# A change to a kernel

A Trainium2 kernel in Tile. Each change is traced through the code before it is run; then its result is given, and at the end why.

## The inputs

From the reference program:

~~~python
D_MODEL = 1024
BATCH = 1
SEQ = 512
DEPTH = 1
DEC_BATCH = 8
DEC_SEQ = 1
PAST_LEN = 4096
PAGE_SIZE = 128
GM_WIDTH = D_MODEL
GM_GROUPS = 4
GM_GROUP_DIM = GM_WIDTH // GM_GROUPS
GM_CHUNK = 128
RET_HEADS = 4
RET_DK = D_MODEL // RET_HEADS
RET_DV = 2 * RET_DK
RET_QK = RET_HEADS * RET_DK
RET_V = RET_HEADS * RET_DV
RET_CHUNK = 128
ROPE_BASE = 10000.0
D_FF = 4 * D_MODEL
EPS = 1e-6
IN_WIDTH = 2 * GM_WIDTH + 2 * RET_QK + 2 * RET_V + 2 * D_MODEL
SPLITS = [GM_WIDTH, 2 * GM_WIDTH, 2 * GM_WIDTH + RET_QK, 2 * GM_WIDTH + 2 * RET_QK,
          2 * GM_WIDTH + 2 * RET_QK + RET_V, 2 * GM_WIDTH + 2 * RET_QK + 2 * RET_V]
kernel_name = "hybrid_gmlp_retention_decoder_step"
_first_inputs = setup_inputs
_narrow_inputs = setup_inputs
~~~

The reference program's inputs, by name, type and shape:

~~~text
x_prompt: float32 [1, 512, 1024]
x_sample: float32 [8, 1, 1024]
state_ret: float32 [1, 8, 4, 256, 512]
norm_mix_g: float32 [1, 1024]
w_in: float32 [1, 1024, 10240]
b_gate: float32 [1, 2048]
gm_ln_g: float32 [1, 1024]
gm_ln_b: float32 [1, 1024]
gm_w_s: float32 [1, 4, 128, 128]
gm_b_s: float32 [1, 4, 128]
w_proj_gm: float32 [1, 1024, 1024]
w_proj_ret: float32 [1, 2048, 1024]
w_out: float32 [1, 1024, 1024]
norm_ffn_g: float32 [1, 1024]
w_up: float32 [1, 1024, 4096]
w_down: float32 [1, 4096, 1024]
norm_final_g: float32 [1024]
~~~

## The kernel

This version passes the check below. Parts that the changes do not touch are left out, as marked.

~~~python
from contextlib import ExitStack
import numpy as np
import concourse.bass as bass
import concourse.tile as tile
from concourse import mybir
from concourse._compat import with_exitstack
F32 = mybir.dt.float32
R = mybir.dt.float32r
AF = mybir.ActivationFunctionType
ALU = mybir.AluOpType
PSUM = bass.MemoryType.PSUM
DRAM = bass.MemoryType.DRAM
P = 128
DM = 1024
SEQ = 512
NS = 8
HC = 260
NH = 4
DK = 256
DV = 512
FF = 4096
EPS = 1e-6
PAST = 4096
N_WARM = 22
LA = 4
PRODS = ("1", "2", "4", "6", "5", "7", "3")
STEPS = ((4, 1, 1, 1), (2, 2, 2, 1), (2, 2, 3, 0))
WHERE = {"1": (0, 0), "2": (4, 0), "4": (4, 128), "7": ("s", 0), "5": ("s", 1), "6": ("s", 2), "3": ("s", 3)}
OPERAND = {"5": 0, "1": 1, "2": 2, "3": 3, "7": 4, "6": 5, "4": 6}
NC = 8
GAPS = ((7, 7, 1, 12, 9), (7, 4, 5, 3, 4), (7, 3, 3, 5, 11), (8, 5, 14, 4, 7))
U0, V0, Q0, K0, VR0, GR0, GA0, GB0 = 0, 1024, 2048, 3072, 4096, 6144, 8192, 9216
def f32(ap):
    return ap.bitcast(F32)
def ffn_order():
    for b, qs in ((0, "15"), (1, "1"), (0, "23647"), (1, PRODS[1:])):
        for q in qs:
            yield "u", b, q
    for c in range(1, NC):
        for i in range(2):
            b = 2 * c + i
            p, d = [("u", b, q) for q in PRODS], [("d", c - 1, 4 * i + n) for n in range(4)]
            for n, k in enumerate(STEPS[0 if b == 2 else 2 if b == 2 * NC - 1 else 1]):
                yield from p[:k]
                del p[:k]
                yield d[n]
    for m in range(8):
        yield "d", NC - 1, m
def ccols(c):
    return c // 2, (c % 2) * 128
@with_exitstack
def trunk_kernel(ctx: ExitStack, tc: tile.TileContext, t: dict, o: dict):
    nc = tc.nc
    V, S, PE, G = nc.vector, nc.scalar, nc.tensor, nc.gpsimd
    gam = [1.0 - 2.0 ** (-5.0 - h) for h in range(NH)]
    base = ctx.enter_context(tc.tile_pool(name="base", bufs=1))
    ps_mm = ctx.enter_context(tc.tile_pool(name="ps_mm", bufs=2, space=PSUM))
    psx = ExitStack()
    ps_s = psx.enter_context(tc.tile_pool(name="ps_s", bufs=1, space=PSUM))
    ps_x = psx.enter_context(tc.tile_pool(name="ps_x", bufs=2, space=PSUM))
    dram = ctx.enter_context(tc.tile_pool(name="dram", bufs=1, space=DRAM))
    h1_d = dram.tile([8, P, 2 * HC], F32, name="h1_d")
    gb_d = dram.tile([8, P, 2 * HC], F32, name="gb_d")
    row_d = [dram.tile([NS, 1024], F32, name=f"row_d{h}") for h in range(NH)]
    w_in = t["w_in"][0]
    tasks, done = [], set()
    def advance(T):
        try:
            w = next(T[0])
            T[1] = 1 if w is None else w
            return True
        except StopIteration:
            return False
    def spawn(g, now=True):
        T = [g, 1]
        if not now or advance(T):
            tasks.append(T)
    def micro():
        for T in list(tasks):
            if isinstance(T[1], int):
                T[1] -= 1
                if T[1] > 0:
                    continue
            elif not T[1]():
                continue
            if not advance(T):
                tasks.remove(T)
    def has(*keys):
        return lambda: all(k in done for k in keys)
    def until(*keys):
        n = 0
        while not has(*keys)():
            micro()
            n += 1
            assert n < 2000, [k for k in keys if k not in done]
    blocks, halves, sums_of = [], [], set()
    def add_block(src, uses):
        blocks.append(src)
        halves.extend((len(blocks) - 1, k0, c0, label) for label, k0, c0 in uses)
    def add_run(w, c, n, label, i0=0):
        for i in range(0, n, 2):
            add_block(w[:, c + 128 * i:c + 128 * (i + 2)],
                      [(f"{label}{i0 + i + j}", 4 * kh, 128 * j) for j in range(2) for kh in range(2)])
    def add_pb(h):
        for i in range(2):
            add_block(t["w_proj_ret"][0][DV * h:DV * (h + 1), 512 * i:512 * (i + 1)],
                      [(f"pb{h}_{4 * i + j}", 0, 128 * j) for j in range(4)])
    def build_stream():
        add_block(w_in[:, V0:V0 + 256], [(f"v{j}", 4 * kh, 128 * j) for kh in range(2) for j in range(2)])
        add_run(w_in, V0 + 256, 6, "v", 2)
        add_run(w_in, U0, 8, "u")
# ... lines 112 to 126 left out
        for kind, b, q in ffn_order():
            if kind == "u":
                if (kind, b) not in where:
                    where[kind, b] = len(blocks)
                    sums_of.add(len(blocks))
                    blocks.append(t["w_up"][0][:, 256 * b:256 * (b + 1)])
                halves.append((where[kind, b], *WHERE[q], f"up{b}_{q}"))
            else:
                if (kind, b, q // 4) not in where:
                    where[kind, b, q // 4] = len(blocks)
                    blocks.append(t["w_down"][0][512 * b:512 * (b + 1), 512 * (q // 4):512 * (q // 4 + 1)])
                halves.append((where[kind, b, q // 4], 0, 128 * (q % 4), f"dn{b}_{q}"))
    build_stream()
    raw_t, wt, sum_t = {}, {}, {}
    reads = [len({"s1", "s2", "s3", "s4"}) if b in sums_of else 0 for b in range(len(blocks))]
    for b, k0, _, _ in halves:
        reads[b] += k0 != "s"
    st = {"blk": 0, "split": 0, "use": 0, "sums": 0, "wpool": lambda i: (base, LA + 1)}
    def load_to(b, need=0):
        while st["blk"] <= min(b, len(blocks) - 1):
            i = st["blk"]
            src = blocks[i]
            if i >= 3 and reads[i - 3]:
                assert i > need, i
                return
            raw = base.tile([P, src.shape[0] // P, src.shape[1]], F32, tag="raw", bufs=3, name="raw")
            src = src.rearrange("(k p) c -> p k c", p=P)
            raw_t[i] = raw
            st["blk"] += 1
            if i == 0:
                return raw, src
            nc.sync.dma_start(out=raw, in_=src)
    def sums(b):
        while st["sums"]:
            yield
        st["sums"] = 4
        raw = raw_t[b]
        q11, q12, q21, q22 = (raw[:, k:k + 4, c:c + 128] for c in (0, 128) for k in (0, 4))
        z = sum_t[b] = st["spool"].tile([P, 4, 4, 128], F32, tag="sums", name="sums")
# ... lines 166 to 171 left out
    def split(i):
        b, k0, c0, _ = halves[i]
        load_to(b + (2 if i and halves[i - 1][0] == b else 1), b)
        if b in sums_of and b not in sum_t:
            sum_t[b] = None
            spawn(sums(b), now=False)
        pool, bufs = st["wpool"](i)
        wh = pool.tile([P, 4, 128], R, tag="wh", bufs=bufs, name="wh")
        wl = pool.tile([P, 4, 128], R, tag="wl", bufs=bufs, name="wl")
        if k0 == "s":
            yield has(("sum", b, c0))
            src = sum_t[b][:, c0]
        else:
            src = raw_t[b][:, k0:k0 + 4, c0:c0 + 128]
        S.activation(out=wh, in_=src, func=AF.Copy)
        yield
        V.tensor_tensor(out=wl, in0=src, in1=f32(wh), op=ALU.subtract)
        reads[b] -= k0 != "s"
        st["sums"] -= k0 == "s"
        wt[i] = (wh, wl)
    def split_to(n):
        while st["split"] <= min(n, len(halves) - 1):
            spawn(split(st["split"]))
            st["split"] += 1
    def take(label):
        i = st["use"]
        assert halves[i][3] == label, (halves[i], label)
        split_to(i + LA)
        while i not in wt:
            micro()
        st["use"] += 1
        return wt.pop(i)
    def prod(ps, w2, j, k, x2, hhs, first, last):
        (wh, wl), (xh_, xl_) = w2, x2
        for q, (w, x) in enumerate(((wh, xh_), (wh, xl_), (wl, xh_))):
            for hh in hhs:
                PE.matmul(ps[:, hh, :HC], lhsT=w[:, j, :], rhs=x[:, k, hh, :],
                          start=(first and q == 0), stop=(last and q == 2))
    def half(ps, label, x2, k0, first, last, need=None):
        w2 = take(label)
        for j in range(4):
            micro()
            if need is not None:
                until((need, k0 + j))
            prod(ps, w2, j, k0 + j, x2, (0, 1), first and j == 0, last and j == 3)
    def mm_tile():
        return ps_mm.tile([P, 2, 512], F32, tag="mm", name="mm")
    def x_tile():
        return ps_x.tile([P, 4, 128], F32, tag="x", name="xps")
    def item(label, x2, need=None, ps=None):
        ps = mm_tile() if ps is None else ps
        half(ps, label, x2, 0, True, False, need)
        half(ps, label, x2, 4, False, True, need)
        return ps
    def tmp():
        return base.tile([P, 2, HC], F32, tag="tmp", bufs=4, name="tmp")
    def tmp4():
        r = base.tile([P, 2 * HC], F32, tag="m4", bufs=2, name="tmp4")
        return r[:, :512].rearrange("p (a b) -> p a b", a=4)
    def hilo(oh, ol, src):
        S.activation(out=oh, in_=src, func=AF.Copy)
        yield
        V.tensor_tensor(out=ol, in0=src, in1=f32(oh), op=ALU.subtract)
    def flat(z):
        return z.rearrange("p h c -> p (h c)")
    def hs8(z):
        return z.rearrange("p (h s) -> p h s", h=2)
    def halves_of(pt):
        return pt.rearrange("p (h a) b -> p h (a b)", h=2)
    gm = ExitStack()
    xp = ExitStack()
    xpool = xp.enter_context(tc.tile_pool(name="xpool", bufs=1, side="right"))
    gpool = gm.enter_context(tc.tile_pool(name="gpool", bufs=1))
    ident = base.tile([P, P], F32, name="ident")
    xT = gpool.tile([P, 8, 2, HC], F32, tag="gu", name="xT")
    vec = base.tile([P, 40], F32, name="vec")
    raw0, src0 = load_to(0)
    def x_in(a, b):
        nc.sync.dma_start(out=xT[:, a:b], in_=t["xT"][:, a:b])
    def w_in0(a, b):
        nc.sync.dma_start(out=raw0[:, a:b], in_=src0[:, a:b])
# ... lines 253 to 263 left out
    g_mix, g_ffn, b_gate, g_fin = vec[:, 0:8], vec[:, 8:16], vec[:, 16:32], vec[:, 32:40]
    ones = base.tile([P, P], F32, name="ones")
    V.memset(ones, 1.0)
    warm = ones.bitcast(mybir.dt.bfloat16)
    neghalf = base.tile([P, 8], F32, name="neghalf")
    G.memset(neghalf, -0.5)
    S.activation(out=neghalf, in_=neghalf, func=AF.Copy)
    ps_w = ps_s.tile([P, 2, 512], F32, tag="st", name="ps_w")
    for i in range(N_WARM):
        PE.matmul(ps_w[:, i % 2, :256], lhsT=warm[:, :P], rhs=warm, start=True, stop=True)
    xh = xpool.tile([P, 8, 2, HC], R, name="xh")
    xl = xpool.tile([P, 8, 2, HC], R, name="xl")
    X = (xh, xl)
    fw = [(base.tile([P, 4, 128], R, tag="wh", bufs=LA + 1, name="wh"),
           base.tile([P, 4, 128], R, tag="wl", bufs=LA + 1, name="wl")) for _ in range(4)]
    st["split"] = st["use"] = 4
    reads[0] = 0
    def first_split(k0, n):
        for j in range(2):
            wh, wl = fw[2 * (k0 // 4) + j]
            ks = slice(k0 % 4, k0 % 4 + n)
            src = raw0[:, k0:k0 + n, 128 * j:128 * (j + 1)]
            S.activation(out=wh[:, ks], in_=src, func=AF.Copy)
            V.tensor_tensor(out=wl[:, ks], in0=src, in1=f32(wh[:, ks]), op=ALU.subtract)
# ... lines 288 to 290 left out
        S.activation(out=xh[:, k], in_=xT[:, k], func=AF.Copy, scale=g_mix[:, k:k + 1])
        V.scalar_tensor_tensor(out=xl[:, k], in0=xT[:, k], scalar=g_mix[:, k:k + 1], in1=f32(xh[:, k]),
                               op0=ALU.mult, op1=ALU.subtract)
        if k == 0:
            first_split(0, 2)
    cbig = base.tile([P, 544], F32, name="cbig")
# ... lines 297 to 301 left out
    sel = base.tile([P, 8], R, name="sel")
    cosr = xpool.tile([P, 2, HC], F32, name="cosr")
    sinr = xpool.tile([P, 2, HC], F32, name="sinr")
    nc.scalar.dma_start(out=cosr, in_=t["c_cos"])
    nc.scalar.dma_start(out=sinr, in_=t["c_sin"])
    def rsqrt_mean(dst, src, scale, n=P):
        V.tensor_scalar(out=dst, in0=src, scalar1=scale, scalar2=EPS, op0=ALU.mult, op1=ALU.add)
        G.tensor_tensor(out=dst, in0=dst, in1=neghalf[:n, :dst.shape[-1]], op=ALU.pow)
    def bcast_rows(rs, out, lag, banks):
        dg = base.tile([P, 2 * HC], F32, tag="m4", bufs=2, name="dg")
# ... lines 312 to 314 left out
        V.tensor_scalar(out=dg[:NS, 512:520], in0=ident[:NS, :NS], scalar1=rs[:NS, 4:5], scalar2=None, op0=ALU.mult)
        yield lag
        pa, pb = banks()
        PE.matmul(pa, lhsT=ones, rhs=dg[:, :512], start=True, stop=True)
        PE.matmul(pb[:, :8], lhsT=ones[:NS, :], rhs=dg[:NS, 512:520], start=True, stop=True)
        yield 2
        V.tensor_copy(out=out[:, :, 0:256], in_=pa.rearrange("p (h a) -> p h a", h=2))
        V.tensor_copy(out=out[:, :, 256:HC], in_=hs8(pb[:, :8]))
    rb = base.tile([P, 2, HC], F32, tag="rb", name="rb")
    def x_banks():
        return [x_tile().rearrange("p a b -> p (a b)") for _ in range(2)]
    rst = base.tile([P, 5], F32, name="rst")
    def token_rsqrt(pool, sq, key, lag, banks):
        rs = rst
        sqs = pool.tile([P, 8], F32, name="sqs")
        V.memset(rs, 1.0)
        V.tensor_copy(out=hs8(sqs), in_=sq[:, :, 256:HC])
        yield lag[0]
        pt, _ = banks()
        for c in range(4):
            hh, off = ccols(c)
            PE.matmul(pt[:, c:c + 1], lhsT=sq[:, hh, off:off + 128], rhs=ones[:, 0:1], start=True, stop=True)
        PE.matmul(pt[:NS, 4:5], lhsT=sqs, rhs=ones[:, 0:1], start=True, stop=True)
        yield
        V.tensor_copy(out=rs[:, 0:4], in_=pt[:, 0:4])
        V.tensor_copy(out=rs[:NS, 4:5], in_=pt[:NS, 4:5])
        rsqrt_mean(rs, rs, 1.0 / DM)
        yield lag[1]
        yield from bcast_rows(rs, rb, lag[2], banks)
        done.add(key)
    def x_norm():
        sq = gpool.tile([P, 2, HC], F32, tag="sw", name="xsq")
# ... lines 347 to 354 left out
        V.tensor_tensor(out=cosr, in0=cosr, in1=rb, op=ALU.mult)
        V.tensor_tensor(out=sinr, in0=sinr, in1=rb, op=ALU.mult)
        S.activation(out=sel, in_=cbig[:, 536:544], func=AF.Copy)
        V.tensor_tensor(out=kd, in0=kd, in1=rst[:, 0:4].unsqueeze(1).to_broadcast([P, NH, 4]), op=ALU.mult)
    def scaled(ps):
        z = tmp()
        V.tensor_tensor(out=z, in0=ps[:, :, :HC], in1=rb, op=ALU.mult)
        return z
    smpv = gpool.tile([P, 8, 8], F32, name="smpv")
    lng = gpool.tile([P, DM], F32, name="lng")
    lnb = gpool.tile([P, DM], F32, name="lnb")
    bsb = gpool.tile([P, 4, 128], F32, name="bsb")
    w00 = gpool.tile([P, 4], F32, name="w00")
    ws2 = gpool.tile([P, 4, 2, 128], R, name="ws2")
    GM = {}
    def ws_prep():
# ... lines 371 to 376 left out
        wsn = flat(gpool.tile([P, 2, HC], F32, tag="sw", name="wsn"))[:, :512].rearrange("p (g i) -> p g i", g=4)
# ... lines 378 to 385 left out
    def v_task(m, ps):
        if m < 2:
            z = gpool.tile([P, 2, 2, HC], F32, tag="xg", bufs=2, name="vraw")[:, 0]
            S.copy(out=z, in_=ps[:, :, :HC])
        yield has("rb")
        if m == 0:
            GM["vtok"] = gpool.tile([P, 4, DM], F32, tag="vtok", name="vtok")
# ... lines 393 to 397 left out
        S.activation(out=z, in_=z, func=AF.Gelu_apprx_tanh)
        yield 3
        V.tensor_copy(out=hs8(smpv[:, m, :]), in_=z[:, :, 256:HC])
        pt = x_tile()
# ... lines 402 to 407 left out
    spawn(x_norm(), now=False)
# ... lines 409 to 411 left out
        for m, ps in ((0, ps0), (1, ps1)):
# ... lines 413 to 417 left out
    spawn(ws_prep(), now=False)
    for m in range(2, 8):
        ps = item(f"v{m}", X, ps=ps_s.tile([P, 2, 512], F32, tag="st", name="ps_v2") if m == 2 else None)
        spawn(v_task(m, ps))
    vnh = gpool.tile([P, 4, DM], R, name="vnh")
    vnl = gpool.tile([P, 4, DM], R, name="vnl")
    gu = gpool.tile([P, 8, 2, HC], F32, tag="gu", name="gu")
    al = gpool.tile([P, 8, 2, HC], R, name="al")
    mixs = gpool.tile([P, 8, 8], F32, name="mixs")
    mv = gpool.tile([P, 5, 2], F32, name="mv")
    gvs = gpool.tile([NS, DM], F32, tag="vs", name="gvs")
    def ln(src, c, n):
        junk = gpool.tile([P, 2, 2, HC], F32, tag="xg", bufs=2, name="junkl").rearrange("p a h c -> p (a h c)")[:n, :DM]
        mu, rs = mv[:n, c, 0:1], mv[:n, c, 1:2]
        S.activation(out=junk, in_=src, func=AF.Copy, accum_out=mu)
        yield
        V.tensor_scalar(out=mu, in0=mu, scalar1=-1.0 / DM, scalar2=None, op0=ALU.mult)
        yield
        S.activation(out=junk, in_=src, func=AF.Square, bias=mu, accum_out=rs)
        V.scalar_tensor_tensor(out=src, in0=src, scalar=mu, in1=lng[:n], op0=ALU.add, op1=ALU.mult)
# ... lines 438 to 440 left out
        V.scalar_tensor_tensor(out=src, in0=src, scalar=rs, in1=lnb[:n], op0=ALU.mult, op1=ALU.add)
# ... lines 442 to 448 left out
        pt = x_tile()
# ... lines 450 to 476 left out
    def gating_all():
        yield has("ws", "mixs", *[("vn", c) for c in range(4)])
        yield
        GM["ah"] = gpool.tile([P, 8, 2, HC], R, tag="vtok", name="ah")
        for ct in range(8):
# ... lines 482 to 484 left out
            pw = ps_s.tile([P, 2, 512], F32, tag="st", name="ps_g") if ct % 2 else None
# ... lines 486 to 505 left out
    def gate_evac(ct, g, m4):
        V.tensor_tensor(out=m4, in0=m4, in1=bsb[:, g, :].unsqueeze(1).to_broadcast([P, 4, 128]), op=ALU.add)
        a = gu[:, ct]
        V.tensor_tensor(out=a[:, :, 256:HC], in0=a[:, :, 256:HC], in1=hs8(mixs[:, ct, :]), op=ALU.mult)
        V.tensor_tensor(out=a[:, :, 0:256], in0=a[:, :, 0:256], in1=halves_of(m4), op=ALU.mult)
        yield 8
        yield from hilo(GM["ah"][:, ct], al[:, ct], a)
        done.add(("a", ct))
    def u_task(m, ps):
        z = scaled(ps)
        yield 4
        S.activation(out=gu[:, m], in_=z, func=AF.Gelu_apprx_tanh)
        done.add(("u", m))
    spawn(ln_all(), now=False)
    spawn(gating_all(), now=False)
    for m in range(8):
        spawn(u_task(m, item(f"u{m}", X)))
    def ga_task(m, ps):
        if m % 2 == 0:
            GM["gaz"] = gpool.tile([P, 2, 2, HC], F32, tag="xg", bufs=2, name="gaz")
        z = GM["gaz"][:, m % 2]
        V.tensor_tensor(out=z, in0=ps[:, :, :HC], in1=rb, op=ALU.mult)
        GM["ga", m] = z
        yield 8
        S.activation(out=z, in_=z, func=AF.Sigmoid, bias=b_gate[:, m:m + 1])
        done.add(("ga", m))
    def pa_task(m, ps):
        z = GM["ga", m]
        yield has(("ga", m))
        V.tensor_tensor(out=z, in0=z, in1=ps[:, :, :HC], op=ALU.mult)
        G.dma_start(out=h1_d[m], in_=flat(z))
# ... lines 537 to 546 left out
    late = ctx.enter_context(tc.tile_pool(name="late", bufs=1))
    acc = late.tile([P, 8, 2, HC], F32, tag="acc", name="pbacc")
    hs = ExitStack()
    hp = hs.enter_context(tc.tile_pool(name="hp", bufs=1))
    state = t["state_ret"][0]
    rT = {}
    def rot():
        return hp.tile([P, 2, HC], F32, tag="rot", bufs=4, name="rot")
    def pb_items(h):
        until(("rs", h), *[("r", h, e) for e in range(4)])
        for m in range(8):
            ps = mm_tile()
            half(ps, f"pb{h}_{m}", rT[h], 0, True, True)
            yield m, ps
        done.add(("pb", h))
    class Head:
        pass
    def rope_first(ps):
        a, b = rot(), rot()
        V.tensor_tensor(out=a, in0=ps[:, :, :HC], in1=cosr, op=ALU.mult)
        V.tensor_tensor(out=b, in0=ps[:, :, :HC], in1=sinr, op=ALU.mult)
        return a, b
    def rope_second(ps, a, b):
        c, d = rot(), rot()
        V.tensor_tensor(out=c, in0=ps[:, :, :HC], in1=sinr, op=ALU.mult)
        V.tensor_tensor(out=d, in0=ps[:, :, :HC], in1=cosr, op=ALU.mult)
        V.tensor_tensor(out=a, in0=a, in1=c, op=ALU.subtract)
        V.tensor_tensor(out=b, in0=b, in1=d, op=ALU.add)
    def make_head(h):
        H = Head()
        g = gam[h]
        H.smp = hp.tile([P, 8, 8], F32, tag="smp", bufs=2, name="smp")
        H.ot = {}
        H.sp = {}
        def samp_cols(j, z):
            V.tensor_copy(out=hs8(H.smp[:, j, :]), in_=z[:, :, 256:HC])
        def k_task(ps, a, b):
            rope_second(ps, a, b)
            yield has(("step", h - 1, 3)) if h else 1
            H.kh = hp.tile([P, 2, 2, HC], R, tag="vkh", name="kh")
            H.kl = hp.tile([P, 2, 2, HC], R, tag="vkl", name="kl")
            H.kth = hp.tile([P, 4, DK], R, tag="kth", name="kth")
            H.ktl = hp.tile([P, 4, DK], R, tag="ktl", name="ktl")
# ... lines 590 to 606 left out
        def q_task(ps, a, b):
            rope_second(ps, a, b)
            yield
            H.q = hp.tile([P, 2, 4, 2, 128], R, tag="q", name="q")
# ... lines 611 to 637 left out
            H.sh = hp.tile([P, 4, 128], R, tag="sh", name="sh")
            H.sl = hp.tile([P, 4, 128], R, tag="sl", name="sl")
            yield from hilo(H.sh, H.sl, m4)
            done.add(("s", h))
        def v_task(e, ps):
# ... lines 643 to 648 left out
            if e == 0:
                H.vh = hp.tile([P, 4, DV], R, tag="vkh", name="vh")
                H.vl = hp.tile([P, 4, DV], R, tag="vkl", name="vl")
# ... lines 652 to 659 left out
        def o_norm(c, po):
            ss = hp.tile([P, 1], F32, tag="ss", bufs=2, name="ss")
            ob = hp.tile([P, DV], F32, tag="ob", bufs=4, name="ob")
# ... lines 663 to 673 left out
        def steps():
            yield has(("kt", h), ("s", h), *[("vt", h, e) for e in range(4)])
            yield 2
            st_ps = ps_s.tile([P, 2, DV], F32, tag="st", name="st_ps")
            Sh = Sl = None
            for c in range(4):
# ... lines 680 to 697 left out
                if c < 3:
                    Sh = hp.tile([P, 2, DV], R, tag="Sh", name="Sh")
                    Sl = hp.tile([P, 2, DV], R, tag="Sl", name="Sl")
# ... lines 701 to 707 left out
                else:
                    dec = float(g ** 511)
                    for d in range(2):
                        fin = base.tile([P, 2 * HC], F32, tag="m4", bufs=2, name="fin")
# ... lines 712 to 714 left out
        def gr_task(e, ps):
# ... lines 716 to 720 left out
            if e == 0:
                H.sgs = hp.tile([P, 4, 2, 4], F32, tag="sgs", bufs=2, name="sgs")
# ... lines 723 to 726 left out
            if h not in rT:
                rT[h] = (hp.tile([P, 4, 2, HC], R, tag="rh", name="rh"),
                         hp.tile([P, 4, 2, HC], R, tag="rl", name="rl"))
# ... lines 730 to 741 left out
        def sp_load(i):
            if i < 16:
                H.sp[i] = hp.tile([P, DV], F32, tag="sp", bufs=4, name="sp")
                nc.sync.dma_start(out=H.sp[i], in_=sview[:, :, i, :])
        def samples():
            yield has(*([("rs", h - 1)] if h else []), *[("vs", h, e) for e in range(4)])
            yield 3
            for j in range(2):
# ... lines 750 to 754 left out
                srow = hp.tile([NS, 512], F32, tag="os", bufs=2, name="srow")
# ... lines 756 to 761 left out
            qp = hp.tile([P, 16], F32, tag="qp", bufs=2, name="qp")
            kp = hp.tile([P, 16], F32, tag="kp", bufs=2, name="kp")
            vp = hp.tile([P, DV], F32, tag="vp", name="vp")
            so = hp.tile([P, DV], F32, tag="so", name="so")
# ... lines 766 to 784 left out
            soh, sol = (hp.tile([P, DV], R, tag=tag, bufs=n, name="so2") for tag, n in (("vp", 1), ("sp", 4)))
            yield from hilo(soh, sol, so)
            yield 7
            po = x_tile().rearrange("p a b -> p (a b)")
            PE.matmul(po[:NS, :], lhsT=sel, rhs=soh, start=True, stop=False)
            PE.matmul(po[:NS, :], lhsT=sel, rhs=sol, start=False, stop=True)
            yield
            ss = hp.tile([P, 1], F32, tag="ss", bufs=2, name="ss_s")
            os_ = hp.tile([NS, DV], F32, tag="os", bufs=2, name="os_")
            S.activation(out=os_, in_=po[:NS], func=AF.Square, accum_out=ss[:NS])
            S.copy(out=os_, in_=po[:NS])
            yield 3
            rsqrt_mean(ss[:NS], ss[:NS], 1.0 / DV, NS)
            yield 2
            S.activation(out=os_, in_=os_, func=AF.Copy, scale=ss[:NS])
            yield has(*[("r", h, e) for e in range(4)])
            yield
            rh, rl = rT[h]
            pt = x_tile()
            pv = pt[:, 0, :32].rearrange("p (e s) -> p e s", e=4)
            for e in range(4):
                PE.transpose(pv[:, e, :], os_[:, 128 * e:128 * (e + 1)], ident[:NS, :NS])
            yield
            rs = tmp4()[:, 0, :32].rearrange("p (e s) -> p e s", e=4)
            for hh in range(2):
                z = rs[:, :, 4 * hh:4 * hh + 4]
                V.tensor_tensor(out=z, in0=pv[:, :, 4 * hh:4 * hh + 4], in1=H.sgs[:, :, hh], op=ALU.mult)
            yield
            for hh in range(2):
                yield from hilo(rh[:, :, hh, 256:HC], rl[:, :, hh, 256:HC], rs[:, :, 4 * hh:4 * hh + 4])
            done.add(("rs", h))
        H.k_task, H.q_task, H.v_task, H.gr_task = k_task, q_task, v_task, gr_task
        H.steps, H.samples = steps, samples
        return H
    def acc_task(h, m, ps):
        if h == 1:
            S.copy(out=acc[:, m], in_=ps[:, :, :HC])
        else:
            V.tensor_tensor(out=acc[:, m], in0=acc[:, m], in1=ps[:, :, :HC], op=ALU.add)
    for h in range(NH):
        H = make_head(h)
        st["gap"] = GAPS[h][0]
        a, b = rope_first(item(f"k{h}_0", X))
        spawn(H.k_task(item(f"k{h}_1", X), a, b))
        spawn(H.samples(), now=False)
        spawn(H.steps(), now=False)
        a, b = rope_first(item(f"q{h}_0", X))
        spawn(H.q_task(item(f"q{h}_1", X), a, b))
# ... lines 833 to 836 left out
        for e in range(4):
            if h and e == 2:
                st["gap"] = GAPS[h][3]
                for m, ps in pb_items(h - 1):
# ... lines 841 to 844 left out
    def gb_task(m, ps):
        z = scaled(ps)
        b = rot()
        nc.sync.dma_start(out=flat(b), in_=h1_d[m])
        yield 6
        S.activation(out=z, in_=z, func=AF.Sigmoid, bias=b_gate[:, 8 + m:9 + m])
        yield 7
        G.dma_start(out=gb_d[m], in_=flat(z))
        V.tensor_tensor(out=acc[:, m], in0=acc[:, m], in1=z, op=ALU.mult)
        yield 8
        V.tensor_tensor(out=acc[:, m], in0=acc[:, m], in1=b, op=ALU.add)
        done.add(("gb", m))
    for m in range(8):
        spawn(gb_task(m, item(f"gb{m}", X)))
    until(*[("gb", m) for m in range(8)])
    xp.close()
    f0s = ExitStack()
    f0 = f0s.enter_context(tc.tile_pool(name="f0", bufs=1, side="right"))
    h2 = (f0.tile([P, 8, 2, HC], R, name="hh_t"), f0.tile([P, 8, 2, HC], R, name="hl_t"))
    lds = {}
    def ld(pool, tag, i):
        a = pool.tile([P, 2, HC], F32, tag=tag, bufs=4, name="ld")
        if i < 8:
            nc.sync.dma_start(out=flat(a), in_=gb_d[i])
        else:
            nc.sync.dma_start(out=a, in_=t["xT"][:, i - 8])
        lds[i] = a
    def h_task(m, ps):
        z = lds.pop(m)
        V.tensor_tensor(out=z, in0=z, in1=ps[:, :, :HC], op=ALU.mult)
        V.tensor_tensor(out=z, in0=z, in1=acc[:, m], op=ALU.add)
        yield 9
        yield from hilo(h2[0][:, m], h2[1][:, m], z)
        done.add(("h", m))
    for i in range(3):
        ld(hp, "rot", i)
    for m, ps in pb_items(NH - 1):
        spawn(h_task(m, ps))
        if m < 5:
            ld(hp, "rot", m + 3)
    until(("h", 7))
    hs.close()
    fsm = ctx.enter_context(tc.tile_pool(name="fsm", bufs=1))
    st["spool"] = fsm
    gps = ExitStack()
    gp = gps.enter_context(tc.tile_pool(name="gp", bufs=1))
    f0b = f0s.enter_context(tc.tile_pool(name="f0b", bufs=1, side="right"))
    XS = (gp.tile([P, 4, 7, HC], R, name="xsh"), gp.tile([P, 4, 7, HC], R, name="xsl"))
    x1 = late.tile([P, 8, 2, HC], F32, tag="acc", name="x1")
    sq = fsm.tile([P, 2, HC], F32, name="sq")
    qa = {}
    def wo_task(m, ps):
        V.tensor_tensor(out=x1[:, m], in0=lds.pop(8 + m), in1=ps[:, :, :HC], op=ALU.add)
        yield
        k = m % 4
        if m < 4:
            q = qa[m] = f0b.tile([P, 3, HC], F32, tag="qa", bufs=4, name="qa")
            b1, b2, ops, key = q[:, 1], q[:, 2], slice(0, 2), "xa"
        else:
            q = f0b.tile([P, 5, HC], F32, tag="qb", bufs=1, name="qb")
            b1, b2, ops, key = q[:, 0], q[:, 1], slice(4, 7), "xc"
        S.activation(out=q[:, 1:3] if m < 4 else q[:, 0:2], in_=x1[:, m], func=AF.Copy, scale=g_ffn[:, m:m + 1])
        if m >= 4:
            yield from hilo(XS[0][:, k, 2:4], XS[1][:, k, 2:4], q[:, 0:2])
            done.add(("xb", k))
        z = sq if m == 0 else tmp()
        S.activation(out=z, in_=x1[:, m], func=AF.Square)
        if m < 4:
            yield
            V.tensor_tensor(out=q[:, 0], in0=b1, in1=b2, op=ALU.subtract)
        else:
            a = qa.pop(k)
            V.tensor_tensor(out=q[:, 2], in0=b2, in1=a[:, 2], op=ALU.subtract)
            V.scalar_tensor_tensor(out=q[:, 3], in0=a[:, 0], scalar=-1.0, in1=b2, op0=ALU.mult, op1=ALU.subtract)
            V.tensor_tensor(out=q[:, 4], in0=b1, in1=q[:, 3], op=ALU.add)
        yield
        yield from hilo(XS[0][:, k, ops], XS[1][:, k, ops], q[:, 0:2] if m < 4 else q[:, 2:5])
        done.add((key, k))
        yield
        if m:
            V.tensor_tensor(out=sq, in0=sq, in1=z, op=ALU.add)
        done.add(("sq", m))
    for i in range(8, 11):
        ld(f0b, "ld", i)
    for m in range(8):
        spawn(wo_task(m, item(f"wo{m}", h2, "h")))
        if m < 5:
            ld(f0b, "ld", m + 11)
    psx.close()
    ps_u = ctx.enter_context(tc.tile_pool(name="ps_u", bufs=1, space=PSUM))
    def bank(tag):
        return ps_u.tile([P, 512], F32, tag=tag, name=f"b{tag}")
    def mm_banks():
        z = mm_tile()
        return z[:, 0], z[:, 1]
    def ffn_norm():
        yield has(*[("sq", m) for m in range(8)])
        yield
        yield from token_rsqrt(fsm, sq, "rb2", (3, 3, 2), mm_banks)
        f0s.close()
        F["pool"] = ctx.enter_context(tc.tile_pool(name="f1", bufs=1, side="right"))
        fin_setup(F["pool"])
        done.add("f1")
    F, U = {}, {}
    def snap(b, key, src):
        yield
        z = U[b, key] = fsm.tile([P, HC], F32, tag="snap", bufs=4, name="snap")
        S.copy(out=z, in_=src)
        done.add(("snap", b, key))
    def up_task(b):
        y1, y2 = tmp(), tmp()
        yield has(("u", b, "2"), ("snap", b, "1"))
        V.tensor_tensor(out=y1[:, 0], in0=U.pop((b, "1")), in1=U[b, "C"][:, :HC], op=ALU.add)
        yield has(("u", b, "4"), ("snap", b, "7"), ("snap", b, "5"))
        u3 = U.pop((b, "7"))
        V.scalar_tensor_tensor(out=y2[:, 1], in0=u3, scalar=-1.0, in1=U.pop((b, "5")), op0=ALU.mult, op1=ALU.subtract)
        V.tensor_tensor(out=y2[:, 0], in0=U[b, "D"][:, :HC], in1=u3, op=ALU.subtract)
        if b % 2 == 0:
            yield has("f1")
            F["a", b // 2] = [F["pool"].tile([P, 4, 2, HC], R, tag=n, bufs=2, name=n) for n in ("ah2", "al2")]
        spawn(act_task(b, 1, y2))
        yield has(("u", b, "3"), ("snap", b, "6"))
        V.tensor_tensor(out=y1[:, 1], in0=U.pop((b, "6")), in1=U[b, "B"][:, :HC], op=ALU.add)
        spawn(act_task(b, 0, y1))
    def act_task(b, i, y):
        yield has("rb2")
        V.scalar_tensor_tensor(out=y, in0=y, scalar=0.0, in1=rb, op0=ALU.max, op1=ALU.mult)
        yield 2
        S.activation(out=y, in_=y, func=AF.Square)
        yield 2
        f = 2 * (b % 2) + i
        ah, al = F["a", b // 2]
        yield from hilo(ah[:, f], al[:, f], y)
        done.add(("a2", b // 2, f))
    def up_product(b, q):
        tag = {"1": "A", "6": "A", "7": "A", "5": "B", "3": "B", "2": "C", "4": "D"}[q]
        first = q in "1524"
        if q == "1":
            spawn(up_task(b), now=False)
            if b == 1:
                z = mm_tile()
                U[b, "A"], U[b, "B"] = z[:, 0], z[:, 1]
        if first and (b, tag) not in U:
            if q == "1" and b:
                until(("snap", b - 1, "7"))
            U[b, tag] = bank(tag)
        ps, op = U[b, tag][:, :HC], OPERAND[q]
        wh, wl = take(f"up{b}_{q}")
        for k in range(4):
            if k % 2 == 0:
                micro()
            until(("xa" if op < 2 else "xb" if op < 4 else "xc", k))
            xh_, xl_ = XS[0][:, k, op], XS[1][:, k, op]
            for n, (w, x) in enumerate(((wh, xh_), (wh, xl_), (wl, xh_))):
                PE.matmul(ps, lhsT=w[:, k, :], rhs=x, start=(first and k + n == 0), stop=(k == 3 and n == 2),
                          skip_group_check=True)
        done.add(("u", b, q))
        if q in "1657":
            spawn(snap(b, q, ps))
    def down_task(m, ps):
        yield
        V.tensor_tensor(out=x1[:, m], in0=x1[:, m], in1=ps[:, :, :HC], op=ALU.add)
    def fin_setup(pool):
        F["sq"] = pool.tile([P, 2, HC], F32, name="fin_sq")
        F["z"] = pool.tile([P, 2, HC], F32, name="fin_z")
        F["rs"] = pool.tile([P, 2, 3], F32, name="rs3")
    def fin_task(m, ps, hh):
        x = x1[:, m, hh]
        V.tensor_tensor(out=x, in0=x, in1=ps, op=ALU.add)
        yield
        z = F["sq"][:, hh] if m == 0 else F["z"][:, hh] if m == 7 else tmp()[:, 0]
        S.activation(out=z, in_=x, func=AF.Square)
        if 0 < m < 7:
            yield
            V.tensor_tensor(out=F["sq"][:, hh], in0=F["sq"][:, hh], in1=z, op=ALU.add)
        done.add(("fin", m, hh))
    cols = (slice(0, 128), slice(128, 256), slice(HC - 128, HC))
    def fin_norm(hh):
        yield has(*[("fin", m, hh) for m in range(7)])
        if hh:
            yield has("sums0")
        za, zb = mm_tile(), mm_tile()
        pts = [za[:, 0, 0:1], za[:, 1, 0:1], zb[:, 0, 0:1]]
        for pt, c in zip(pts, cols):
            PE.matmul(pt, lhsT=F["sq"][:, hh, c], rhs=ones[:, 0:1], start=True, stop=False)
        yield has(("fin", 7, hh))
        if hh == 0:
            yield 2
        for pt, c in zip(pts, cols):
            PE.matmul(pt, lhsT=F["z"][:, hh, c], rhs=ones[:, 0:1], start=False, stop=True)
        if hh == 0:
            yield
        rs = F["rs"][:, hh, :]
        for q, pt in enumerate(pts):
            V.tensor_scalar(out=rs[:, q:q + 1], in0=pt, scalar1=1.0 / DM, scalar2=EPS, op0=ALU.mult, op1=ALU.add)
        done.add(f"sums{hh}")
        G.tensor_tensor(out=rs, in0=rs, in1=neghalf[:, :3], op=ALU.pow)
        if hh == 0:
            yield 2
        dg = base.tile([P, 2 * HC], F32, tag="m4", bufs=2, name="dg2")[:, :HC]
        for q, n in enumerate((128, 128, 4)):
            V.tensor_scalar(out=dg[:, 128 * q:128 * q + n], in0=ident[:, 128 - n:], scalar1=rs[:, q:q + 1],
                            scalar2=None, op0=ALU.mult)
        if hh == 0:
            yield 3
        pb = zb[:, 1, :HC]
        PE.matmul(pb, lhsT=ones, rhs=dg, start=True, stop=True)
        if hh == 0:
            yield
        for m in range(8):
            y = x1[:, m, hh]
            V.scalar_tensor_tensor(out=y, in0=y, scalar=g_fin[:, m:m + 1], in1=pb, op0=ALU.mult, op1=ALU.mult)
            if m % 2:
                q = nc.sync if m % 4 == 1 else nc.scalar
                q.dma_start(out=o["yT"][:, m - 1:m + 1, hh], in_=x1[:, m - 1:m + 1, hh])
                if hh == 0:
                    yield
    spawn(ffn_norm(), now=False)
    n_last = len(halves) - 8
    for kind, c, q in ffn_order():
        if kind == "u":
            up_product(c, q)
        elif c < NC - 1:
            until(*[("a2", c, k) for k in range(4)])
            ps = mm_tile()
            half(ps, f"dn{c}_{q}", F["a", c], 0, True, True)
            spawn(down_task(q, ps))
    gps.close()
    wp = ctx.enter_context(tc.tile_pool(name="wp", bufs=1))
    st["wpool"] = lambda i: (base, LA + 1) if i < n_last + 4 else (wp, 4)
    spawn(fin_norm(0), now=False)
    spawn(fin_norm(1), now=False)
    ww = {}
    for hh in range(2):
        for m in range(8):
            ps = bank("ABCD"[m % 4])[:, :HC]
            if hh == 0:
                ww[m] = take(f"dn{NC - 1}_{m}")
            wh, wl = ww[m]
            ah, al = F["a", NC - 1]
            for i, k in enumerate((0, 1, 3, 2)):
                if k % 2 == 0:
                    micro()
                until(("a2", NC - 1, k))
                for n, (w, x) in enumerate(((wh, ah), (wh, al), (wl, ah))):
                    PE.matmul(ps, lhsT=w[:, k, :], rhs=x[:, k, hh, :], start=(i + n == 0), stop=(i == 3 and n == 2))
            spawn(fin_task(m, ps, hh))
    while tasks:
        micro()
def constants():
    a = np.arange(DK // 2, dtype=np.float32) * (np.float32(1) / np.float32(DK // 2 - 1))
# ... lines 1096 to 1110 left out
    for s in range(NS):
        tab[16 * s:16 * (s + 1), 536 + s] = 1.0
    return {"c_ident": np.eye(P, dtype=np.float32), "c_tab": tab.astype(np.float32),
            "c_cos": np.cos(ang).astype(np.float32), "c_sin": np.sin(ang).astype(np.float32)}
_INS = ["x_prompt", "x_sample", "state_ret", "norm_mix_g", "w_in", "b_gate", "gm_ln_g", "gm_ln_b", "gm_w_s", "gm_b_s",
        "w_proj_gm", "w_proj_ret", "w_out", "norm_ffn_g", "w_up", "w_down", "norm_final_g"]
_OUTS = [("yT", (P, 8, 2, HC)), ("new_p", (1, 1, NH, DK, DV)), ("new_s", (1, NS, NH, DK, DV)),
         ("gm_v", (1, NS, 1, DM))]
def layout(inputs):
    a = {n: np.ascontiguousarray(inputs[n]) for n in _INS}
    x, xs = a["x_prompt"][0], a["x_sample"][:, 0]
    cols = np.concatenate([x[:256], xs[:4], x[256:], xs[4:]], axis=0)
    a["xT"] = np.ascontiguousarray(cols.reshape(2, HC, 8, P).transpose(3, 2, 0, 1))
    vecs = np.concatenate([a["norm_mix_g"][0], a["norm_ffn_g"][0], a["b_gate"][0], a["norm_final_g"]]).reshape(40, P)
    a["vecs"] = np.ascontiguousarray(vecs.T)
    a["wsT"] = np.ascontiguousarray(a["gm_w_s"][0].transpose(2, 0, 1))
    a.update(constants())
    return a
def _build(arrays):
    import concourse.bacc as bacc
    nc = bacc.Bacc("TRN2", target_bir_lowering=False, num_devices=1)
    t = {}
    for name, a in arrays.items():
        t[name] = nc.dram_tensor(f"in_{name}", a.shape, mybir.dt.from_np(a.dtype), kind="ExternalInput").ap()
    o = {name: nc.dram_tensor(f"out_{name}", shape, F32, kind="ExternalOutput").ap() for name, shape in _OUTS}
    with tile.TileContext(nc) as tc:
        with tc.manual_schedule():
            trunk_kernel(tc, t, o)
    return nc
def kernel(**inputs):
    from concourse.bass_utils import run_bass_kernel_spmd
    arrays = layout(inputs)
    nc = _build(arrays)
    r = run_bass_kernel_spmd(nc, [{f"in_{n}": a for n, a in arrays.items()}], core_ids=[0])
    out = {n: r.results[0][f"out_{n}"] for n, _ in _OUTS}
    rows = np.ascontiguousarray(out["yT"].transpose(2, 3, 1, 0)).reshape(2, HC, DM)
    y_p, y_s = (np.ascontiguousarray(z) for z in (rows[:, :256], rows[:, 256:]))
    return (y_p.reshape(1, SEQ, DM), y_s.reshape(NS, 1, DM), out["new_p"], out["new_s"], out["gm_v"])
~~~

## The check

Each version is built for the chip and then run in the instruction-level simulator with its race detector on. The run must end, and the outputs must be finite and agree with the reference within bounds. A version can fail by a data race, a semaphore race, a deadlock, NaN or inf, wrong values, a read of memory that it has not written, or a refusal by the build. The simulator fills memory that was never written with NaN and refuses most reads of bytes that still belong to an earlier tile. Tile gives a tile its slot at its first write; tiles of one tag take their slots in the order in which the code first writes them, while other ready work may be reordered; a deadlock over slots is found when the kernel is built. The race detector takes semaphore waits and drains, with what follows from them, as order. Queue order serves between TensorE's matmuls and transposes, except in the row-tile case below; on another engine it does not order a compute instruction's write after an earlier compute instruction's read, whatever the distance. It also counts as data races, when nothing orders them, two engines on one PSUM bank and 32-partition quadrant, reads included; two matmuls from different row tiles of one tiling mode into one bank and quadrant; and two Pool instructions in which different Q7 cores both read or both write the same 16 partitions, the cores being counted from each operand's start partition. A wait on an engine's compute instruction covers its earlier compute instructions. Most reads of SBUF or PSUM bytes last written under another tensor's name are refused, padding included.

## Change 1, to the kernel above

~~~diff
--- before.py
+++ after.py
@@ -25,17 +25,19 @@
 LA = 4
 PRODS = ("1", "2", "4", "6", "5", "7", "3")
 STEPS = ((4, 1, 1, 1), (2, 2, 2, 1), (2, 2, 3, 0))
-WHERE = {"1": (0, 0), "2": (4, 0), "4": (4, 128), "7": ("s", 0), "5": ("s", 1), "6": ("s", 2), "3": ("s", 3)}
-OPERAND = {"5": 0, "1": 1, "2": 2, "3": 3, "7": 4, "6": 5, "4": 6}
+PLAIN = (("a", 0, 0), ("b", 0, 128), ("c", 4, 0), ("d", 4, 128))
+WHERE = {**{q: (k, c) for q, k, c in PLAIN}, "1": (0, 0), "2": (4, 0), "4": (4, 128), "7": ("s", 0), "5": ("s", 1), "6": ("s", 2), "3": ("s", 3)}
+OPERAND = {"1": 0, "2": 2, "3": 3, "5": 4, "7": 5, "6": 6, "4": 7}
 NC = 8
 GAPS = ((7, 7, 1, 12, 9), (7, 4, 5, 3, 4), (7, 3, 3, 5, 11), (8, 5, 14, 4, 7))
 U0, V0, Q0, K0, VR0, GR0, GA0, GB0 = 0, 1024, 2048, 3072, 4096, 6144, 8192, 9216
 def f32(ap):
     return ap.bitcast(F32)
 def ffn_order():
-    for b, qs in ((0, "15"), (1, "1"), (0, "23647"), (1, PRODS[1:])):
-        for q in qs:
-            yield "u", b, q
+    for q in "abcd":
+        yield "u", 0, q
+    for q in PRODS:
+        yield "u", 1, q
     for c in range(1, NC):
         for i in range(2):
             b = 2 * c + i
@@ -128,7 +130,8 @@
             if kind == "u":
                 if (kind, b) not in where:
                     where[kind, b] = len(blocks)
-                    sums_of.add(len(blocks))
+                    if b:
+                        sums_of.add(len(blocks))
                     blocks.append(t["w_up"][0][:, 256 * b:256 * (b + 1)])
                 halves.append((where[kind, b], *WHERE[q], f"up{b}_{q}"))
             else:
@@ -889,41 +892,44 @@
     gps = ExitStack()
     gp = gps.enter_context(tc.tile_pool(name="gp", bufs=1))
     f0b = f0s.enter_context(tc.tile_pool(name="f0b", bufs=1, side="right"))
-    XS = (gp.tile([P, 4, 7, HC], R, name="xsh"), gp.tile([P, 4, 7, HC], R, name="xsl"))
+    XS = (gp.tile([P, 4, 8, HC], R, name="xsh"), gp.tile([P, 4, 8, HC], R, name="xsl"))
     x1 = late.tile([P, 8, 2, HC], F32, tag="acc", name="x1")
     sq = fsm.tile([P, 2, HC], F32, name="sq")
-    qa = {}
     def wo_task(m, ps):
         V.tensor_tensor(out=x1[:, m], in0=lds.pop(8 + m), in1=ps[:, :, :HC], op=ALU.add)
         yield
-        k = m % 4
-        if m < 4:
-            q = qa[m] = f0b.tile([P, 3, HC], F32, tag="qa", bufs=4, name="qa")
-            b1, b2, ops, key = q[:, 1], q[:, 2], slice(0, 2), "xa"
-        else:
-            q = f0b.tile([P, 5, HC], F32, tag="qb", bufs=1, name="qb")
-            b1, b2, ops, key = q[:, 0], q[:, 1], slice(4, 7), "xc"
-        S.activation(out=q[:, 1:3] if m < 4 else q[:, 0:2], in_=x1[:, m], func=AF.Copy, scale=g_ffn[:, m:m + 1])
-        if m >= 4:
-            yield from hilo(XS[0][:, k, 2:4], XS[1][:, k, 2:4], q[:, 0:2])
-            done.add(("xb", k))
+        xh_, xl_ = (z[:, m % 4, 2 * (m // 4):2 * (m // 4) + 2] for z in XS)
+        S.activation(out=xh_, in_=x1[:, m], func=AF.Copy, scale=g_ffn[:, m:m + 1])
         z = sq if m == 0 else tmp()
         S.activation(out=z, in_=x1[:, m], func=AF.Square)
-        if m < 4:
-            yield
-            V.tensor_tensor(out=q[:, 0], in0=b1, in1=b2, op=ALU.subtract)
-        else:
-            a = qa.pop(k)
-            V.tensor_tensor(out=q[:, 2], in0=b2, in1=a[:, 2], op=ALU.subtract)
-            V.scalar_tensor_tensor(out=q[:, 3], in0=a[:, 0], scalar=-1.0, in1=b2, op0=ALU.mult, op1=ALU.subtract)
-            V.tensor_tensor(out=q[:, 4], in0=b1, in1=q[:, 3], op=ALU.add)
-        yield
-        yield from hilo(XS[0][:, k, ops], XS[1][:, k, ops], q[:, 0:2] if m < 4 else q[:, 2:5])
-        done.add((key, k))
+        yield
+        V.scalar_tensor_tensor(out=xl_, in0=x1[:, m], scalar=g_ffn[:, m:m + 1], in1=f32(xh_), op0=ALU.mult,
+                               op1=ALU.subtract)
+        done.add(("g", m))
         yield
         if m:
             V.tensor_tensor(out=sq, in0=sq, in1=z, op=ALU.add)
         done.add(("sq", m))
+    def xs_sums():
+        for k in range(4):
+            yield has(("sq", k + 4))
+            yield 2
+            q = fsm.tile([P, 4, HC], F32, tag="xq", name="xq")
+            r = fsm.tile([P, 4, HC], F32, tag="xr", name="xr")
+            for i in range(2):
+                m = k + 4 * i
+                S.activation(out=q[:, 2 * i:2 * i + 2], in_=x1[:, m], func=AF.Copy, scale=g_ffn[:, m:m + 1])
+            yield 2
+            V.tensor_tensor(out=r[:, 0:2], in0=q[:, 0:4:3], in1=q[:, 1:2].to_broadcast([P, 2, HC]), op=ALU.subtract)
+            V.scalar_tensor_tensor(out=r[:, 2], in0=r[:, 0], scalar=-1.0, in1=q[:, 3], op0=ALU.mult, op1=ALU.subtract)
+            yield
+            V.tensor_tensor(out=r[:, 3], in0=q[:, 2], in1=r[:, 2], op=ALU.add)
+            yield
+            S.activation(out=XS[0][:, k, 4:8], in_=r, func=AF.Copy)
+            yield 2
+            V.tensor_tensor(out=XS[1][:, k, 4:8], in0=r, in1=f32(XS[0][:, k, 4:8]), op=ALU.subtract)
+            done.add(("xs", k))
+    spawn(xs_sums(), now=False)
     for i in range(8, 11):
         ld(f0b, "ld", i)
     for m in range(8):
@@ -934,13 +940,12 @@
     ps_u = ctx.enter_context(tc.tile_pool(name="ps_u", bufs=1, space=PSUM))
     def bank(tag):
         return ps_u.tile([P, 512], F32, tag=tag, name=f"b{tag}")
-    def mm_banks():
-        z = mm_tile()
-        return z[:, 0], z[:, 1]
+    def norm_banks():
+        return bank("C"), bank("D")
     def ffn_norm():
         yield has(*[("sq", m) for m in range(8)])
         yield
-        yield from token_rsqrt(fsm, sq, "rb2", (3, 3, 2), mm_banks)
+        yield from token_rsqrt(fsm, sq, "rb2", (3, 3, 2), norm_banks)
         f0s.close()
         F["pool"] = ctx.enter_context(tc.tile_pool(name="f1", bufs=1, side="right"))
         fin_setup(F["pool"])
@@ -962,13 +967,13 @@
         if b % 2 == 0:
             yield has("f1")
             F["a", b // 2] = [F["pool"].tile([P, 4, 2, HC], R, tag=n, bufs=2, name=n) for n in ("ah2", "al2")]
-        spawn(act_task(b, 1, y2))
+        spawn(act_task(b, 1, y2, y2))
         yield has(("u", b, "3"), ("snap", b, "6"))
         V.tensor_tensor(out=y1[:, 1], in0=U.pop((b, "6")), in1=U[b, "B"][:, :HC], op=ALU.add)
-        spawn(act_task(b, 0, y1))
-    def act_task(b, i, y):
+        spawn(act_task(b, 0, y1, y1))
+    def act_task(b, i, x, y):
         yield has("rb2")
-        V.scalar_tensor_tensor(out=y, in0=y, scalar=0.0, in1=rb, op0=ALU.max, op1=ALU.mult)
+        V.scalar_tensor_tensor(out=y, in0=x, scalar=0.0, in1=rb, op0=ALU.max, op1=ALU.mult)
         yield 2
         S.activation(out=y, in_=y, func=AF.Square)
         yield 2
@@ -976,16 +981,32 @@
         ah, al = F["a", b // 2]
         yield from hilo(ah[:, f], al[:, f], y)
         done.add(("a2", b // 2, f))
+    def up_plain(q):
+        i, kh = "abcd".index(q) % 2, "abcd".index(q) // 2
+        if kh == 0:
+            U["plain", i] = mm_tile()
+        ps, w2 = U["plain", i], take(f"up0_{q}")
+        for j in range(4):
+            micro()
+            until(("g", 4 * kh + j))
+            for n, (w, x) in enumerate(((w2[0], XS[0]), (w2[0], XS[1]), (w2[1], XS[0]))):
+                for hh in range(2):
+                    PE.matmul(ps[:, hh, :HC], lhsT=w[:, j, :], rhs=x[:, j, 2 * kh + hh], start=(kh + j + n == 0),
+                              stop=(kh == 1 and j == 3 and n == 2))
+        if kh == 1:
+            spawn(plain_task(i, ps), now=False)
+    def plain_task(i, ps):
+        yield has("f1")
+        if i == 0:
+            F["a", 0] = [F["pool"].tile([P, 4, 2, HC], R, tag=n, bufs=2, name=n) for n in ("ah2", "al2")]
+        yield from act_task(0, i, ps[:, :, :HC], tmp())
     def up_product(b, q):
         tag = {"1": "A", "6": "A", "7": "A", "5": "B", "3": "B", "2": "C", "4": "D"}[q]
         first = q in "1524"
         if q == "1":
             spawn(up_task(b), now=False)
-            if b == 1:
-                z = mm_tile()
-                U[b, "A"], U[b, "B"] = z[:, 0], z[:, 1]
-        if first and (b, tag) not in U:
-            if q == "1" and b:
+        if first:
+            if q == "1" and b > 1:
                 until(("snap", b - 1, "7"))
             U[b, tag] = bank(tag)
         ps, op = U[b, tag][:, :HC], OPERAND[q]
@@ -993,7 +1014,8 @@
         for k in range(4):
             if k % 2 == 0:
                 micro()
-            until(("xa" if op < 2 else "xb" if op < 4 else "xc", k))
+            if op > 3:
+                until(("xs", k))
             xh_, xl_ = XS[0][:, k, op], XS[1][:, k, op]
             for n, (w, x) in enumerate(((wh, xh_), (wh, xl_), (wl, xh_))):
                 PE.matmul(ps, lhsT=w[:, k, :], rhs=x, start=(first and k + n == 0), stop=(k == 3 and n == 2),
@@ -1023,23 +1045,29 @@
         yield has(*[("fin", m, hh) for m in range(7)])
         if hh:
             yield has("sums0")
-        za, zb = mm_tile(), mm_tile()
-        pts = [za[:, 0, 0:1], za[:, 1, 0:1], zb[:, 0, 0:1]]
+        za = mm_tile()
+        zb, pb = (bank(z) for z in "AB") if hh else (lambda z: (z[:, 0], z[:, 1]))(mm_tile())
+        pts = (za[:, 0, 0:1], za[:, 1, 0:1], zb[:, 0:1])
         for pt, c in zip(pts, cols):
             PE.matmul(pt, lhsT=F["sq"][:, hh, c], rhs=ones[:, 0:1], start=True, stop=False)
         yield has(("fin", 7, hh))
-        if hh == 0:
+        if hh:
+            fin_pair(*rest.pop(0))
+        else:
             yield 2
         for pt, c in zip(pts, cols):
             PE.matmul(pt, lhsT=F["z"][:, hh, c], rhs=ones[:, 0:1], start=False, stop=True)
         if hh == 0:
             yield
         rs = F["rs"][:, hh, :]
-        for q, pt in enumerate(pts):
-            V.tensor_scalar(out=rs[:, q:q + 1], in0=pt, scalar1=1.0 / DM, scalar2=EPS, op0=ALU.mult, op1=ALU.add)
+        for a, b in ((rs[:, 0:2].unsqueeze(2), za[:, :, 0:1]), (rs[:, 2:3], pts[2])):
+            V.tensor_scalar(out=a, in0=b, scalar1=1.0 / DM, scalar2=EPS, op0=ALU.mult, op1=ALU.add)
         done.add(f"sums{hh}")
         G.tensor_tensor(out=rs, in0=rs, in1=neghalf[:, :3], op=ALU.pow)
-        if hh == 0:
+        if hh:
+            while rest:
+                fin_pair(*rest.pop(0))
+        else:
             yield 2
         dg = base.tile([P, 2 * HC], F32, tag="m4", bufs=2, name="dg2")[:, :HC]
         for q, n in enumerate((128, 128, 4)):
@@ -1047,23 +1075,27 @@
                             scalar2=None, op0=ALU.mult)
         if hh == 0:
             yield 3
-        pb = zb[:, 1, :HC]
+        pb = pb[:, :HC]
         PE.matmul(pb, lhsT=ones, rhs=dg, start=True, stop=True)
         if hh == 0:
             yield
-        for m in range(8):
-            y = x1[:, m, hh]
-            V.scalar_tensor_tensor(out=y, in0=y, scalar=g_fin[:, m:m + 1], in1=pb, op0=ALU.mult, op1=ALU.mult)
-            if m % 2:
-                q = nc.sync if m % 4 == 1 else nc.scalar
-                q.dma_start(out=o["yT"][:, m - 1:m + 1, hh], in_=x1[:, m - 1:m + 1, hh])
-                if hh == 0:
-                    yield
+            rest.extend((hh, m, pb) for m in (2, 4, 6))
+        fin_pair(hh, 0, pb)
+        if hh:
+            for m in (2, 4, 6):
+                fin_pair(hh, m, pb)
+    rest = []
+    def fin_pair(hh, m, pb):
+        for i in (m, m + 1):
+            y = x1[:, i, hh]
+            V.scalar_tensor_tensor(out=y, in0=y, scalar=g_fin[:, i:i + 1], in1=pb, op0=ALU.mult, op1=ALU.mult)
+        q = nc.scalar if m % 4 else nc.sync
+        q.dma_start(out=o["yT"][:, m:m + 2, hh], in_=x1[:, m:m + 2, hh])
     spawn(ffn_norm(), now=False)
     n_last = len(halves) - 8
     for kind, c, q in ffn_order():
         if kind == "u":
-            up_product(c, q)
+            up_product(c, q) if c else up_plain(q)
         elif c < NC - 1:
             until(*[("a2", c, k) for k in range(4)])
             ps = mm_tile()
~~~

### Trace

**1. Hunks in diff order.**
- `PLAIN`, `WHERE`, `OPERAND`: four labels a to d, and operand indices for an 8-wide `XS`.
- `ffn_order`: block 0 becomes a, b, c, d; block 1 runs all seven `PRODS`.
- `build_stream`: block 0 leaves `sums_of`.
- `XS` goes from 7 to 8 operands. `qa`/`qb` leave `f0b`; `xq`/`xr` join `fsm`. `wo_task` shrinks and `xs_sums` is new.
- `mm_banks` becomes `norm_banks` on PSUM tags C and D.
- `act_task` gets separate input and output. `up_plain` and `plain_task` are new, using two `mm` tiles. Block 1 moves from `mm` to tags A and B.
- `up_product` waits on `xs` only for `op > 3`.
- `fin_norm`: hh=1 uses tags A and B, the two `za` sums are read at once, and `fin_pair` with `rest` defers output.

**2. Do the operands still mean the same?** Old slots held b11-b12 ("5"), b11 ("1"), b21, b22, b22-b12 ("7"), -(b11-b12)-b22 ("6") and b21 plus that ("4"). New `wo_task` writes index `2*(m//4)` onward, so 0..3 = b11, b12, b21, b22, and "1":0, "2":2, "3":3 fit. In `xs_sums`, `q[:, 0:4:3]` picks 0 and 3, minus `q[:,1]`: r0 = b11-b12 ("5":4) and r1 = b22-b12 ("7":5). r2 = -r0-q3 ("6":6) and r3 = q2+r2 ("4":7). All seven agree.

**3. Block 0.** a=(0,0), b=(0,128), c=(4,0), d=(4,128). `up_plain` gives i=0,1,0,1 and kh=0,0,1,1. It reads `x[:, j, 2*kh+hh]`, the row group that the weight half covers. `start` is true only at kh=j=n=0, once per hh, and each hh is its own 2 KiB bank. The Trainium skill's PSUM page says a first matmul clears bits only in its own bank and quadrants, so the group left open in tile 0 survives the start in tile 1. `stop` falls on kh=1, j=3, n=2. `f = 2*(b%2)+i` = 0, 1, matching the down rows.

**4. Stream counters.** `reads` for block 0 is 0+4, and four splits decrement it. Block 1 is 4 for sums plus 3 plain uses. Call up0's block B: up1=B+1, up2=B+2, dn0=B+3, up3=B+4. Loading B+2 needs `reads[B-1]`=0, and `up2_1` is split only at the take of `up1_6`, after the last wo uses. B+3 needs block 0's four splits, done by then; B+4 is first required after block 1's splits. `assert i > need` holds. Part of `sums` is left out, but only its set of blocks changes. `spool` is set before `wo` is used.

**5. Ordering of C and D.** `pt, _ = banks()` takes C and leaves a D tile unwritten; a tile gets a slot only at its first write, so D stays free. Could the norm's second C/D pair be traced after block 1 holds them? A D tile of block 1 is read only after `("snap", b, "7")`, so a later `pb` matmul ahead of product 7 in PE order would deadlock. Count `micro` calls after `wo_task(7)` is spawned: 1 gives Copy and Square, 2 gives `("g",7)`, 3 gives `("sq",7)`; `ffn_norm` passes its `has` in 3 as well, since it sits later in `tasks`. At 4 comes `sqs`, at 7 the `pt` matmuls, at 8 the copies, at 11 `dg`, at 13 `pa`/`pb`, at 15 the copies, `rb2` and `f1`. `up_plain` alone makes 16 calls, and product 1 two more, before product 2 writes C. Extra calls in `take` only move the norm earlier against the stream. Part of `bcast_rows` is left out; on the printed yields C and D are read before block 1 writes them.

**6. The two `mm` slots.** Both are held by `U["plain", i]` until `plain_task` reads them after `f1`. Does anything need `mm` before that? The norm now uses C and D, block 1 uses A to D, and the next `mm_tile` is `dn0_0`, behind `until(("a2", 0, k))`. `f1` depends on no `mm` tile. Task 0 (spawned near call 12) creates `F["a",0]` about call 15; task 1 is spawned after d. Block 1's `act_task` reaches `F["a",0]` later still, since it waits for product 7. No cycle.

**7. `tmp`, four slots.** plain0 is first written near call 16 and plain1 near 19; block 1's y1 follows products 1 and 2, and its y2 comes after product 7. That is four tiles, and the plain ones are drained by S and V instructions within about five calls. A fifth arrives with block 2.

**8. Block 1 on A and B, then block 2.** The start flag comes with "1" (A), "5" (B), "2" (C), "4" (D); 6 and 7 add onto A, 3 onto B. Each snap is traced at the next `micro`, before the next product on A. Block 2's "1" waits for `("snap", 1, "7")` (`b > 1`); the V read of D follows in the next calls, before block 2's "4". B is read after product 3, and block 2's "5" comes later. Plain operands 0, 2, 3 need no wait: c and d waited for every `("g", m)`. Operands above 3 wait for `("xs", k)`.

**9. `xs_sums` as instructions.** `xq` and `xr` are single-slot; for k+1 the S writes follow V reads already traced. All operands are SBUF starting at partition 0, so the Vector page's cross-quadrant hang does not arise. In `act_task` the plain input is one PSUM tensor beside `rb` in SBUF, within the PSUM page's limit of one PSUM tensor input for VectorE.

**10. Space.** Left: `XS` +2·4·260·4 = 8320 B and `xq`/`xr` 8320 B, together 16640. Right, at the `wo` stage: minus `qa` 12480 and `qb` 5200, that is 17680. The peak there falls by 1040 B. With `f1` open the right side is about 37464 B against 59280 B before at the `wo` stage; +16640 stays below. At `wp`, `gp` is gone. PSUM is `mm` 4 banks plus A to D, 8 in all.

**11. Final norm.** hh=0 takes two `mm` tiles: za, and zb/pb in the second. Is `rest` filled before hh=1 pops it? In the hh=1 loop fin_norm(0) reaches its first matmuls at call 1, `sums0` at 5, the `pb` matmul at 10 and `rest.extend` at 11. fin_norm(1) needs `("fin", 6, 1)`, traced near call 16, so it pops at about 19. `za` for hh=1 uses the slot of hh=0's za, read at call 5; hh=0's pb stays live in the other slot until the deferred pairs.

hh=1's A and B follow m=4 and m=5, whose V reads come before `("fin", 6, 1)`; m=6 and m=7 use C and D. `za[:, :, 0:1]` and `rs[:, 0:2].unsqueeze(2)` are both [P,2,1]. The sums' open groups lie in three separate banks. Pairs 0, 2, 4, 6 cover every row for both hh, and each DMA follows its two V writes in the trace.

**12. Weighing.** No step leads to a failure. The riskiest new access is the norm's use of C and D beside block 1; it is closed by the sixteen `micro` calls of `up_plain` against `pa, pb = banks()` at call 13. Deferred `rest` is next, closed by call 11 against 19. The remaining doubt lies in left-out lines of `bcast_rows` and in how the builder accepts the new views. The forecast is a pass.

Verdict before the run: it passes the check (chance of passing: 88 in 100).

### Result

The version passed the check. It also gave the right result on a Trainium2 chip.

## Why change 1 passed

A near version deadlocked:

~~~text
DeadlockException: Deadlock detected!
Tile mm_13548 (needed by I-13551, InstMatmult from kernel.py::1051) is waiting for a slot of tag 'mm' (without tag= or offset=, a tile's tag is its name) of pool 'ps_mm' (bufs=2); all of that tag's slots are held by mm_13397, mm_13547.
If the tiles on a line above must be live at the same time, raise bufs= for their tag or give some of them another tag.
  line 1174, in kernel: nc = _build(arrays)
  line 1167, in _build: with tile.TileContext(nc) as tc:
~~~

From that version to this one:

~~~diff
--- before.py
+++ after.py
@@ -1046,6 +1046,7 @@
         if hh:
             yield has("sums0")
-        za, zb = mm_tile(), mm_tile()
-        pts = (za[:, 0, 0:1], za[:, 1, 0:1], zb[:, 0, 0:1])
+        za = mm_tile()
+        zb, pb = (bank(z) for z in "AB") if hh else (lambda z: (z[:, 0], z[:, 1]))(mm_tile())
+        pts = (za[:, 0, 0:1], za[:, 1, 0:1], zb[:, 0:1])
         for pt, c in zip(pts, cols):
             PE.matmul(pt, lhsT=F["sq"][:, hh, c], rhs=ones[:, 0:1], start=True, stop=False)
@@ -1075,5 +1076,5 @@
         if hh == 0:
             yield 3
-        pb = zb[:, 1, :HC]
+        pb = pb[:, :HC]
         PE.matmul(pb, lhsT=ones, rhs=dg, start=True, stop=True)
         if hh == 0:
~~~

The tightest place is `fin_norm(1)` on the two `ps_mm` slots. Half 0's broadcast result `pb` lies in an `mm` tile, and `rest.extend((hh, m, pb) for m in (2, 4, 6))` defers three pairs that still read it. They are traced only when half 1 runs `rest.pop(0)`, after its first sums matmuls.

So just one `mm` slot is available to half 1. This version takes one, `za = mm_tile()`, and gets `zb` and `pb` from `bank(z) for z in "AB"`; `m=4` and `m=5`, the last users of A and B, have their V reads traced before `("fin", 6, 1)`.

The near version wrote `za, zb = mm_tile(), mm_tile()` for both halves. By the code, `mm_13397` is then half 0's `zb`, which holds `pb`, `mm_13547` half 1's `za`, and `mm_13548` half 1's `zb`, whose first writer, `I-13551`, is an `InstMatmult`. The deferred readers of pairs 4 and 6 come, in VectorE's fixed written order, behind the `V.tensor_scalar` that reads half 1's `zb` and so needs that matmul, so the slot never frees. The message gives the rule: a tile waits while all `bufs=2` slots of its tag are held. That build produced no program. The `lambda` branch keeps half 0's `pb` as the second bank of its tile, as before.

The trace in hindsight. The forecast was right. Step 11 decided it: "hh=0's pb stays live in the other slot until the deferred pairs", with half 1 on A and B, is the arrangement that the near version lacked. Its call counts recount: `sums0` at 5, the `pb` matmul at 10, `rest.extend` at 11, the pop at 19. Step 10's bytes recount too: 16640 against 17680, and 37464 against 59280. One detail of step 8 is false: by `until(("g", 4 * kh + j))`, c and d wait only for `("g", 4)` to `("g", 7)`, while a and b wait for 0 to 3; its conclusion stands, since all eight are done before block 1 starts. Step 12 ranked the norm's C and D first and left the `mm` slot count out of its summary. Step 4 touched the partly unprinted `sums`, and step 5 the partly unprinted `bcast_rows`; the pass settles both doubts and the builder's acceptance of the new views, and the chip run gave the right result.

To carry over. When a change defers reads of a pool tile past the next user of its tag, count the slots still held at that user's first write, and give it another tag if no slot is free and the deferred reads stand, in their engine's fixed written order, behind work that needs that write.
